# Gated causal attention layer followed by a gated convolution layer, 256 rows

A Trainium2 kernel in raw Bass, and a series of changes to it. Each change is traced through the code, then its result is given.

Five instruction streams run side by side and are ordered only by semaphores. Weights pass through rings: the sync engine loads units of two slices into `raw`, the scalar engine writes the high part `w_hi`, the vector engine (in places GpSimd) writes the remainder `w_lo`, and the tensor engine forms three products for each pair of column tile and row tile of a slice into the PSUM tensor `acc` and raises `w_used[slot]`; `rounds` gives the count to wait for in a ring of four. Four column groups give q, k, v and a gate, scaled by an inverse root mean square that comes from column squares summed on GpSimd and over partitions by the tensor engine. Masked softmax, gating, an output projection and a residual into `xrow` follow. The second half projects again, applies a gated unit, 31 taps, a layer norm and a gate, and ends with the last projection, residual and store.

## The inputs

The reference program's inputs, by name, type and shape:

~~~text
x: float32 [1, 256, 2048]
pre_norm_g: float32 [2, 2048]
post_norm_g: float32 [2, 2048]
attn_w_in: float32 [1, 2048, 8192]
attn_w_out: float32 [1, 2048, 2048]
conv_w_in: float32 [1, 2048, 6144]
conv_b_in: float32 [1, 4096]
conv_w_dw: float32 [1, 31, 2048]
conv_b_dw: float32 [1, 2048]
conv_ln_g: float32 [1, 2048]
conv_ln_b: float32 [1, 2048]
conv_w_out: float32 [1, 2048, 2048]
conv_b_out: float32 [1, 2048]
~~~

## The kernel

This version passes the check below. Parts that the changes do not touch are left out, as marked.

~~~python
import numpy as np
from contextlib import ExitStack
import concourse.bass as bass
from concourse import mybir
P = 128
SEQ = 256
D = 2048
MT = SEQ // P
KT = D // P
NCOL = 512
SL_K = 2
SLICES = KT // SL_K
RING = 4
LOADS = 4
G = 4
NG = D // NCOL
HALF = 64
TAPS = 31
PAD = TAPS - 1
UW = PAD + SEQ
SCALE = float(P) ** -0.5
RMS_EPS = 1e-6
LN_EPS = 1e-5
S_QKVZ = 0
S_OUT0 = S_QKVZ + 4 * NG * SLICES
S_AG = S_OUT0 + NG * SLICES
S_Z = S_AG + 2 * NG * SLICES
S_OUT1 = S_Z + NG * SLICES
V_PRE0, V_PRE1, V_BA, V_BG, V_BDW, V_LNG, V_LNB = range(0, 7 * KT, KT)
NPRE = 2 * KT
NVEC = 5 * KT
X_CHUNKS = ((0, 1), (1, 2), (2, 4), (4, 6), (6, 8), (8, 12), (12, KT))
COLUMN_SQUARES_AT = {10: (0, 1), 11: (2, 3), 12: (4, 5), 13: (6, 7)}
ROWS_LOAD_AT = 8
COLUMN_MEAN_AT = 10
EVICT_Q = 11
FIRST_EVICT_Q, FIRST_TURN_Q = 14, 17
ROOT_AT = 27
STAT_AT = 25
ROWS_AT = (7, 9, 11, 23)
LEAD = 2
SPLIT_AFTER = ((), (), (2,), (3,), (4, 5), (6,), (7, 8), (9,))
FINE = 2
STAGED = 4
OUT_PARTS = ([slice(c, c + NCOL) for c in range(0, D, NCOL)],
             [slice(512, 1024), slice(1024, 1536), slice(1536, 1856), slice(1856, D)])
POOL_PARTS = [slice(0, 256), slice(256, 512)]
BLK = 32
BIASED_AT = {(0, 20): 1, (1, 14): 2, (2, 9): 3, (3, 5): 4, (4, 2): 5, (4, 26): 6, (5, 22): 7}
GLU_AT = {(0, 25): 1, (1, 19): 2, (2, 14): 3, (3, 10): 4, (4, 7): 5, (5, 1): 6, (5, 27): 7}
# ... lines 51 to 54 left out
FINAL_AT = (0, 4, 8, 10)
SILU_AT = (1, 6)
# ... lines 57 to 60 left out
TURN_Q, TURN_K = 15, 24
SCORES_AT = 26
TURN_P, VALUES_AT, GATE_ROWS_AT, TURN_U, SPLIT_U = 2, 4, 7, 8, 13
def build(nc, x, x_cols, vectors, tap_cols, post_g, w_in0, w_out0, w_in1, b_in, w_out1, b_out,
          rope_cos, rope_sin, identity, causal, out):
    f32, f32r = mybir.dt.float32, mybir.dt.float32r
    ALU, ACT, AX = mybir.AluOpType, mybir.ActivationFunctionType, mybir.AxisListType
    ctx = ExitStack()
    with ctx:
        def sem(name):
            return ctx.enter_context(nc.semaphore(name))
        arena = ctx.enter_context(nc.sbuf_tensor("arena", [P, 207 * 256], f32))
        KB = 1024
# ... lines 74 to 86 left out
        A = 80 * KB
# ... lines 88 to 90 left out
        B = 112 * KB
# ... lines 92 to 119 left out
        C = 176 * KB
# ... lines 121 to 151 left out
        acc = ctx.enter_context(nc.psum_tensor("acc", [P, 2, MT, NCOL], f32))
        X = [ctx.enter_context(nc.psum_tensor(f"X{i}", [P, NCOL], f32)) for i in range(4)]
# ... lines 154 to 233 left out
        def conv_bank(e):
            return X[1 + e % 2]
        def out0_bank(n, m):
            return X[2 + m][:] if n == 2 else acc[:, n % 2, m]
        block = ctx.enter_context(nc.Block())
        def cols(w):
            return w.rearrange("(t p) n -> p t n", p=P)
        def rounds(first, it, per, s):
            in_loop = first == S_AG and not isinstance(it, int)
            shift = RING if in_loop or first + s >= S_AG + RING else 0
            return it * (per // RING) + (first + s - shift) // RING + 1
        def apart(first, it, s):
            return first == S_AG and isinstance(it, int) and it == 0 and s < RING
        def hi_of(first, it, s):
            return w_first[s][0][:] if apart(first, it, s) else w_hi[:, s % RING]
        def lo_of(first, it, s):
            return w_first[s][1][:] if apart(first, it, s) else w_lo[:, s % RING]
        def units(h, m):
            return SLICES + (RING * m + h + 1 if h < RING else RING + h + 1)
        def col_chunk(t):
            return next(i for i, (_, end) in enumerate(X_CHUNKS) if t < end)
        def units_T(h, m):
            return units(h, m) - SLICES
        def of_tile(t, even, pair, count):
            return (even, t // 2 + 1) if t % 2 == 0 else (pair, count)
        def of_tile_x(t, count):
            return (tile_xhi[t // 2], 1) if t % 2 == 0 else (xhi_ready, count)
        def loaded(first, it, per, s):
            n = it * (per // 2 // LOADS) + (first + s) // 2 // LOADS + 1
            if first == S_AG:
                return 16 * n + 16 * (n - S_AG // 2 // LOADS)
            return 16 * n + (16 * ((S_Z - S_AG) // 2 // LOADS) if first > S_AG else 0)
        @block.sync
        def _(sp):
            def load(first, it, per, j, w, col, k_group=None):
                u = first // 2 + j
                slot = u % LOADS
# ... lines 271 to 279 left out
            def w_load(n, first, last, done):
                k = 2 * SL_K * n
                sp.dma_start(raw[:, n, first:last + 1], wv[:, k + first:k + last + 1, 0:NCOL]).then_inc(done, 16)
            def col_load(i):
                a, b = X_CHUNKS[i]
                sp.dma_start(x_col[:, a:b], x_cols[:, a:b]).then_inc(col_in[i], 16)
# ... lines 286 to 306 left out
            for j in range(5, 16):
                load(S_QKVZ, 0, 32, j, w_in0[0], (j // 4) * D)
                if j == ROWS_LOAD_AT:
                    sp.dma_start(xrow[:], xv).then_inc(x_in, 16)
            with sp.Fori(1, NG) as g:
                for j in range(16):
                    load(S_QKVZ, g, 32, j, w_in0[0], g * NCOL + (j // 4) * D)
            for j in range(16):
                n, part = OUT0_ORDER[2 * j]
                load(S_OUT0, 0, 32, j, w_out0[0], n * NCOL, part // 2)
                if j == 3:
                    sp.wait_ge(w_used[RING - 1], rounds(S_OUT0, 0, 0, -1))
                    sp.dma_start(gpost0[:], post_g[0:1].to_broadcast([P, D])).then_inc(gpost0_in, 16)
            def pair_load(i, j):
                    u = S_AG // 2 + j
                    for r in (0, 1):
                        old = 2 * j + r - 2 * LOADS
                        if not isinstance(i, int):
                            sp.wait_ge(lo_ready[old % RING], rounds(S_AG, i, 16, old))
                        elif 0 <= old < RING:
                            sp.wait_ge(first_lo[old], 1)
                        else:
                            sp.wait_ge(lo_ready[old % RING], rounds(S_AG - 2 * LOADS, 0, 16, 2 * j + r))
                    kg = j % 4
                    for e in (0, 1):
# ... lines 332 to 335 left out
            for j in range(8):
                pair_load(0, j)
                if j == 6:
                    sp.wait_ge(w_used[RING - 1], rounds(S_OUT0, 0, 0, 4 * SLICES - 1))
                    sp.dma_start(brow[:], b_in[0:1].to_broadcast([P, 2 * D])).then_inc(bias_in, 16)
            with sp.Fori(1, NG) as i:
# ... lines 342 to 346 left out
            for j in range(16):
                n, part = OUT1_ORDER[2 * j]
                load(S_OUT1, 0, 32, j, w_out1[0], n * NCOL, part // 2)
                if j == 5:
                    sp.wait_ge(w_used[RING - 1], rounds(S_OUT1, 0, 0, -1))
                    sp.dma_start(gpost1[:], post_g[1:2].to_broadcast([P, D])).then_inc(bcast1_in, 16)
                    sp.dma_start(bout[:], b_out[0:1].to_broadcast([P, D])).then_inc(bcast1_in, 16)
            ov = out.rearrange("b (m p) n -> p (b m) n", p=P)
            def store(m, c, ready, count):
                sp.wait_ge(ready, count)
                sp.dma_start(ov[:, m, c], xrow[:, m, c]).then_inc(stored, 16)
# ... lines 358 to 368 left out
        def _(pe):
# ... lines 370 to 379 left out
            def slice_products(first, it, per, s, hi, lo, place=None, banks=None, pause=None):
                slot = s % RING
                block_no, part = place or (s // SLICES, s % SLICES)
                par = (first // SLICES + block_no) % 2
                pe.wait_ge(lo_ready[slot], rounds(first, it, per, s))
                order = [(i, m) for i in range(SL_K) for m in range(MT)]
                for n, (i, m) in enumerate(order):
                    k = SL_K * part + i
                    rows = slice(m * P, (m + 1) * P)
                    a = banks[m][:] if banks else acc[:, par, m]
                    nc.tensor.matmul(a, hi[:, k, rows], w_hi[:, slot, i], start=(k == 0), stop=False)
                    nc.tensor.matmul(a, hi[:, k, rows], w_lo[:, slot, i], start=False, stop=False)
                    last = nc.tensor.matmul(a, lo[:, k, rows], w_hi[:, slot, i], start=False,
                                            stop=(k == KT - 1 or n == pause))
                last.then_inc(w_used[slot], 1)
            def pair_T(rows, bank, tile):
                for i in range(2):
                    for m in range(MT):
                        last = nc.tensor.transpose(bank[:, i * SEQ + m * P:i * SEQ + (m + 1) * P],
                                                   rows[:, m, (tile + i) * P:(tile + i + 1) * P], ident[:])
                return last
            def row_T(h, m):
                pe.wait_ge(x1_ready[m], h + 1)
                for i in range(2):
                    last = nc.tensor.transpose(X[h % 4][:, i * SEQ + m * P:i * SEQ + (m + 1) * P],
                                               xrow[:, m, (2 * h + i) * P:(2 * h + i + 1) * P], ident[:])
                last.then_inc(xT_done, 1)
# ... lines 407 to 414 left out
            def input_T(h):
                for m in range(MT):
                    pe.wait_ge(x1_ready[m], h + 1)
                pe.wait_ge(xlo_ready, units(h - 4, 1))
                pair_T(xrow, X[h % 4], 2 * h).then_inc(xT_done, 1)
            def staged_products(h):
# ... lines 421 to 425 left out
                for p, (xs, ws, needs) in enumerate(passes):
                    for which, count in needs:
                        pe.wait_ge(which, count)
                    for i in range(SL_K):
                        k = SL_K * h + i
                        for m in range(MT):
                            last = nc.tensor.matmul(acc[:, 0, m], xs[:, k, m * P:(m + 1) * P],
                                                    ws[:, slot, i], start=(k == 0 and p == 0), stop=False)
                last.then_inc(w_used[slot], 1)
            def tile_products(t):
                slot = t // 2
# ... lines 437 to 446 left out
                if t % 2:
                    last.then_inc(w_used[slot], 1)
            def first_block():
                for t in range(2 * FINE):
                    tile_products(t)
                for h in range(FINE, SLICES):
                    if h < STAGED:
                        staged_products(h)
                    else:
                        pe.wait_ge(xlo_ready, h + 1)
                        slice_products(S_QKVZ, 0, 32, h, xT_hi, xT_lo)
            def column_mean():
                pe.wait_ge(col_sum, SLICES)
                for m in range(MT):
                    for i in range(2):
                        last = nc.tensor.matmul(X[0][:, 2 * m:2 * m + 2], sq_sum[:, i * SEQ + m * P:i * SEQ + (m + 1) * P],
                                                m_half, start=(i == 0), stop=(i == 1))
                last.then_inc(col_mean, 1)
            def keep_clock(n):
                for _ in range(n):
                    nc.tensor.matmul(acc[:, 0, 0], idle[:], idle[:].rearrange("p (o c) -> p o c", o=1)
                                     .to_broadcast([P, NCOL // P, P]), start=True, stop=True)
            pe.wait_ge(const_set, 1)
            keep_clock(8)
            first_block()
            def scores(g, h):
                s = X[h]
                nc.tensor.matmul(s[:, P:2 * P], qT[:, h, P:SEQ], kT[:, h, 0:P], start=True, stop=True)
                nc.tensor.matmul(s[:, 0:P], qT[:, h, 0:P], kT[:, h, 0:P], start=True, stop=True)
                nc.tensor.matmul(s[:, 2 * P:3 * P], qT[:, h, P:SEQ], kT[:, h, P:SEQ], start=True, stop=True
                                 ).then_inc(s_done, 1)
            def values(g):
                pe.wait_ge(pT_ready, G * (g + 1))
                pe.wait_ge(rows_out, 4 * g + 3)
                for h in range(G):
                    c = slice(h * P, (h + 1) * P)
                    nc.tensor.matmul(X[0][:, c], pT[:, h, 0:P], v_row[:, 0, c], start=True, stop=True)
                    nc.tensor.matmul(X[1][:, c], pT[:, h, P:2 * P], v_row[:, 0, c], start=True, stop=False)
                    last = nc.tensor.matmul(X[1][:, c], pT[:, h, 2 * P:3 * P], v_row[:, 1, c],
                                            start=False, stop=True)
                last.then_inc(pv_done, 1)
            def group(g, first):
                for s in range(SLICES if first else 0, 4 * SLICES):
                    if s % SLICES == 0 and not (first and s < 2 * SLICES):
                        pe.wait_ge(rows_out, 4 * g + s // SLICES - 1)
                    slice_products(S_QKVZ, g, 32, s, xT_hi, xT_lo)
                    if s == VALUES_AT and not first:
                        values(g - 1)
                    if s == COLUMN_MEAN_AT and first:
                        column_mean()
                    if s == SCORES_AT:
                        if not first:
                            pe.wait_ge(u_ready, g)
                        pe.wait_ge(qT_ready, 4 * (g + 1))
                        pe.wait_ge(kT_ready, 4 * (g + 1))
                        for h in range(G):
                            scores(g, h)
            group(0, True)
            with pe.Fori(1, NG) as g:
                group(g, False)
            for s in range(4 * SLICES):
# ... lines 508 to 512 left out
                if n == 0 and part % 2 == 0:
                    pe.wait_ge(ulo_ready, part // 2 + 1)
                if s < 4 * SLICES - RING:
                    slice_products(S_OUT0, 0, 0, s, uT_hi, uT_lo, (n, part), X[2:4] if n == 2 else None)
# ... lines 517 to 519 left out
            for s in last_slices:
                pe.wait_ge(lo_ready[s % RING], rounds(S_OUT0, 0, 0, s))
                last = row_products(S_OUT0, s, 0, uT_hi, uT_lo)
            last.then_inc(row0_done, 1)
            for s in last_slices:
                if s == last_slices[-1]:
# ... lines 526 to 528 left out
                    row_T(1, 0)
                row_products(S_OUT0, s, 1, uT_hi, uT_lo).then_inc(w_used[s % RING], 1)
            acc_free(20)
            def first_rows(h, m):
                pe.wait_ge(first_lo[h], 1)
                pe.wait_ge(xlo_ready, units(h, m))
                last = row_products(S_AG, h, m, xT_hi, xT_lo)
                if m:
                    last.then_inc(first_used[h], 1)
# ... lines 538 to 558 left out
            def conv_input_pair(h, buf, first):
                pe.wait_ge(glu_ready, h + 1)
                if not first:
                    pe.wait_ge(upad_ready, h)
                pair_T(ag_row[:, buf], X[0], 0).then_inc(agT_done, 1)
# ... lines 564 to 597 left out
            def last_gate_T():
                pe.wait_ge(rows_out, 28 + NG)
                for b in range(2):
                    last = pair_T(z_row1, X[2 + b], G * (NG - 1) + 2 * b)
                last.then_inc(zT_done, 1)
# ... lines 603 to 610 left out
                if s == STAT_AT:
                    statistics_wide()
            for s in range(4 * SLICES):
                n, part = OUT1_ORDER[s]
                if part == 0:
                    acc_free(32 + n)
                if n == 0 and part % 2 == 0:
                    pe.wait_ge(vlo_ready, part // 2 + 1)
                if s < 4 * SLICES - RING:
                    slice_products(S_OUT1, 0, 0, s, vT_hi, vT_lo, (n, part),
                                   pause=SL_K * MT - 1 if s == 4 * SLICES - RING - 1 else None)
                if s == 1:
                    last_gate_T()
            def last_products(m):
                for s in range(4 * SLICES - RING, 4 * SLICES):
                    slot = s % RING
                    pe.wait_ge(lo_ready[slot], rounds(S_OUT1, 0, 0, s))
                    for i in range(SL_K):
                        k = SL_K * (s % SLICES) + i
                        rows = slice(m * P, (m + 1) * P)
                        a = acc[:, 1, m]
                        nc.tensor.matmul(a, vT_hi[:, k, rows], w_hi[:, slot, i], start=False, stop=False, skip_group_check=m == 1)
                        nc.tensor.matmul(a, vT_hi[:, k, rows], w_lo[:, slot, i], start=False, stop=False, skip_group_check=m == 1)
                        last = nc.tensor.matmul(a, vT_lo[:, k, rows], w_hi[:, slot, i], start=False,
                                                stop=(k == KT - 1),
                                                skip_group_check=m == 1)
                return last
            last_products(0).then_inc(row0_done, 1)
            pe.wait_ge(biased_ready, 1)
            last_products(1).then_inc(row1_done, 1)
        @block.scalar
        def _(act):
            def high(first, it, per, s):
                u = first // 2 + s // 2
                slot = s % RING
                if isinstance(it, int) and first + it == 0 and s == 2:
                    act.wait_ge(half_in, 16)
                else:
# ... lines 649 to 654 left out
                if first or not isinstance(it, int) or it or s >= RING:
                    act.wait_ge(w_used[slot], rounds(first, it, per, s) - 1)
                nc.scalar.activation(w_hi[:, slot], raw[:, u % LOADS, 2 * half:2 * half + 2], ACT.Copy
                                     ).then_inc(hi_ready[slot], 1)
            def block_rows(first, it, per, s, dst, scale, func=ACT.Copy):
                act.wait_ge(w_used[RING - 1], rounds(first, it, per, s))
                par = ((first + s) // SLICES) % 2
                for m in range(MT):
                    last = nc.scalar.activation(dst[:, m], acc[:, par, m], func, scale=scale[:, m:m + 1])
                last.then_inc(rows_out, 1)
# ... lines 665 to 682 left out
            def column_high(h):
                act.wait_ge(col_in[col_chunk(2 * h)], 16)
                for t in (2 * h, 2 * h + 1):
                    last = nc.scalar.activation(xT_hi[:, t], x_col[:, t], ACT.Copy,
                                                scale=vec[:, V_PRE0 + t:V_PRE0 + t + 1])
                last.then_inc(xhi_ready, 1)
            def squares(junk, row, m, n, before):
                if before:
                    act.wait_ge(ssq_ready, before)
                nc.scalar.activation(junk, row, ACT.Square, accum_out=ssq[:, m, n:n + 1]).then_inc(ssq_ready, 1)
            act.dma_start(vec[:], vectors).then_inc(vec_in, 16)
            act.wait_ge(const_set, 2)
            nc.scalar.activation(small[:, 112:114], m_half, ACT.Copy)
            act.wait_ge(vec_in, 16)
            def tile_high(t):
                h, c = t // 2, t % 2
                if t:
                    act.wait_ge(col_in[col_chunk(t)], 16)
                    nc.scalar.activation(xT_hi[:, t], x_col[:, t], ACT.Copy, scale=vec[:, V_PRE0 + t:V_PRE0 + t + 1]
                                         ).then_inc(xhi_ready if c else tile_xhi[h], 1)
                if t == 2 * FINE - 1:
                    act.wait_ge(raw_ready[0], 16)
                else:
                    act.wait_ge(tile_in[t], 16)
                nc.scalar.activation(w_hi[:, h, c], raw[:, 0, t], ACT.Copy
                                     ).then_inc(hi_ready[h] if c else tile_whi, 1)
# ... lines 709 to 716 left out
            def column_squares(n):
                if n >= 2:
                    act.wait_ge(col_sum, n - 1)
                nc.scalar.activation(sq[n % 2][:], x_col[:, 2 * n:2 * n + 2].rearrange("p t r -> p (t r)"), ACT.Square
                                     ).then_inc(ssq_ready, 1)
            def heads_high(g):
                act.wait_ge(uT_ready, 4 * (g + 1))
                for b in range(2):
                    last = nc.scalar.activation(uT_hi[:, bass.ds(g * 4 + 2 * b, 2)], uT[:, 2 * b:2 * b + 2], ACT.Copy)
                last.then_inc(uhi_ready, 1)
            def group_end(s, g):
                if s == 3:
                    if not (isinstance(g, int) and g == 0):
                        act.wait_ge(u_ready, g)
                    block_rows(S_QKVZ, g, 32, 31, z_row, rms[0], ACT.Silu)
                if s == SPLIT_U:
                    heads_high(g)
# ... lines 734 to 741 left out
                last.then_inc(p_ready, 1)
            def group(g, first):
                for s in range(SLICES + LEAD if first else 0, 4 * SLICES):
                    high(S_QKVZ, g, 32, s)
                    if not first:
                        group_end(s, g - 1)
                    if first:
                        for n in COLUMN_SQUARES_AT.get(s, ()):
                            column_squares(n)
                    if s == (FIRST_EVICT_Q if first else EVICT_Q):
                        if first:
                            act.wait_ge(rms_ready, 1)
                        block_rows(S_QKVZ, g, 32, 7, q_row, rms[0])
                    if s == 19:
                        block_rows(S_QKVZ, g, 32, 15, k_row, rms[0])
                    if s == 27:
                        if not first:
                            act.wait_ge(pv_done, g)
                        block_rows(S_QKVZ, g, 32, 23, v_row, rms[0])
                    if s in (29, 30, 31):
                        exponentials(g, s - 29, first)
                    if s == 31:
                        exponentials(g, 3, first)
# ... lines 765 to 767 left out
            def out0_squares(n):
                for m in range(MT):
                    if n == NG - 1 and m == 0:
                        act.wait_ge(row0_done, 1)
                    else:
                        act.wait_ge(w_used[OUT0_LAST[n] % RING], rounds(S_OUT0, 0, 0, OUT0_LAST[n]))
                    squares(junk1[:], out0_bank(n, m), m, n, 8 + MT * n + m)
                    if n == NG - 1 and m == 0:
# ... lines 776 to 788 left out
            def row_squares(n, m):
                act.wait_ge(x1_ready[m], 2 * n + 2)
                squares(junk2[:], xrow[:, m, n * NCOL:(n + 1) * NCOL], m, n, 16 + NG * m + n)
# ... lines 792 to 815 left out
            def sigmoids(e):
                act.wait_ge(rows_out, 20 + e + 1)
                if e >= 2:
                    act.wait_ge(glu_ready, e - 1)
                nc.scalar.activation(sig[:, e % 2], ag_row[:, e % 2, :, SEQ:2 * SEQ], ACT.Sigmoid
                                     ).then_inc(sig_ready, 1)
# ... lines 822 to 844 left out
            def affine_silu(n):
                act.wait_ge(norm_ready, n + 1)
                for t in range(4 * n, 4 * n + 4):
                    last = nc.scalar.activation(cT[:, t], cT[:, t], ACT.Silu, scale=vec[:, V_LNG + t:V_LNG + t + 1],
                                                bias=vec[:, V_LNB + t:V_LNB + t + 1])
                last.then_inc(silu_ready, 1)
            def final_high(n):
                act.wait_ge(t_ready, n + 1)
                nc.scalar.activation(vT_hi[:, 4 * n:4 * n + 4], cT[:, 4 * n:4 * n + 4], ACT.Copy).then_inc(vhi_ready, 1)
            for s in range(4 * SLICES):
                high(S_Z, 0, 0, s)
# ... lines 856 to 870 left out
            def out1_squares(n):
                for m in range(MT):
                    if n == NG - 1 and m == 1:
                        act.wait_ge(row1_done, 1)
                        y = acc[:, 1, 1]
                    else:
# ... lines 877 to 879 left out
            def x1_to_banks():
                for n in range(1, NG):
                    nc.scalar.activation(X[n][:], xrow[:, 1, n * NCOL:(n + 1) * NCOL], ACT.Copy).then_inc(x1_copied, 1)
            def scaled_parts():
                act.wait_ge(rms_ready, 6)
                act.wait_ge(yg_ready, MT * (NG - 1))
                for c in POOL_PARTS:
                    nc.scalar.activation(yg1[:, 1, c], yg1[:, 1, c], ACT.Copy, scale=rms[3][:, 1:2]).then_inc(scaled, 1)
            for s in range(4 * SLICES):
                high(S_OUT1, 0, 0, s)
# ... lines 890 to 901 left out
        def _(dve):
            def low(first, it, per, s):
                u = first // 2 + s // 2
                slot = s % RING
                half = s % 2
                if apart(first, it, s):
                    dve.wait_ge(first_hi[s], 1)
                else:
                    dve.wait_ge(hi_ready[slot], rounds(first, it, per, s))
                nc.vector.tensor_tensor(lo_of(first, it, s), raw[:, u % LOADS, 2 * half:2 * half + 2],
                                        hi_of(first, it, s).bitcast(f32), ALU.subtract
                                        ).then_inc(first_lo[s] if apart(first, it, s) else lo_ready[slot], 1)
# ... lines 914 to 938 left out
            def mean_square(first):
                nc.vector.tensor_scalar(mean_sq, first, 1.0 / D, RMS_EPS, ALU.mult, ALU.add).then_inc(ms_ready, 1)
            def mean_of_parts(ready, count):
                dve.wait_ge(ssq_ready, ready)
                nc.vector.reduce_sum(mean_sum, ssq, AX.X).then_inc(sum_ready, 1)
                dve.wait_ge(sum_ready, count)
                mean_square(mean_sum)
# ... lines 946 to 971 left out
            dve.wait_ge(rope_in, 48)
            def column_mean():
                dve.wait_ge(col_mean, 1)
                sums = X[0][:, 0:2 * MT].rearrange("p (m c) -> p m c", c=2)[:, :, 0]
                nc.vector.tensor_scalar(mean_sq, sums, -2.0 / D, RMS_EPS, ALU.mult, ALU.add).then_inc(ms_ready, 1)
            def gate_outputs(g):
                dve.wait_ge(pv_done, g + 1)
# ... lines 979 to 989 left out
            def heads_low(g):
# ... lines 991 to 995 left out
                last.then_inc(ulo_ready, 1)
            def turn(dst, row, a, done):
                for b in range(4):
                    last = nc.vector.transpose(
                        dst[b * BLK:(b + 1) * BLK].rearrange("p h (m c) -> p m h c", m=MT)
                        [:, :, :, a * BLK:(a + 1) * BLK],
                        row[a * BLK:(a + 1) * BLK].rearrange("p m (h c) -> p m h c", h=G)
                        [:, :, :, b * BLK:(b + 1) * BLK])
                last.then_inc(done, 1)
# ... lines 1005 to 1012 left out
            def inverse_sums(g):
                dve.wait_ge(p_ready, G * (g + 1))
                nc.vector.reciprocal(small[:, 44:52], small[:, 36:44]).then_inc(inv_ready, 1)
            def turn_heads(a, g):
                if a == 0:
                    dve.wait_ge(u_ready, g + 1)
                    if not (isinstance(g, int) and g == 0):
                        dve.wait_ge(ulo_ready, g)
                turn(uT, u_row, a, uT_ready)
            def group_end(s, g):
                if s == TURN_P:
                    inverse_sums(g)
                if s in range(TURN_P, TURN_P + 4):
                    turn_probs(s - TURN_P)
                if s == GATE_ROWS_AT:
                    gate_outputs(g)
                if s in range(TURN_U, TURN_U + 4):
                    turn_heads(s - TURN_U, g)
                if s == SPLIT_U:
                    heads_low(g)
            def maxima(g, h):
                dve.wait_ge(s_done, G * g + h + 1)
                diagonal = X[h][:].rearrange("p (i t k) -> p i t k", i=2, t=2)[:, :, 0]
                nc.vector.tensor_tensor(diagonal, diagonal, mask[:].rearrange("p (i k) -> p i k", i=1)
                                        .to_broadcast([P, 2, P]), ALU.add).then_inc(masked, 1)
                dve.wait_ge(masked, G * g + h + 1)
                nc.vector.reduce_max(row_max[:, h, 0:1], X[h][:, 0:P], AX.X)
                nc.vector.reduce_max(row_max[:, h, 1:2], X[h][:, P:3 * P], AX.X).then_inc(max_ready, 1)
                dve.wait_ge(max_ready, G * g + h + 1)
                nc.vector.tensor_scalar(neg_max[:, h], row_max[:, h], -SCALE, None, ALU.mult
                                        ).then_inc(negmax_ready, 1)
            def group(g, first):
                for s in range(SLICES + LEAD if first else 0, 4 * SLICES):
                    low(S_QKVZ, g, 32, s)
                    if s == COLUMN_MEAN_AT + RING and first:
                        column_mean()
                    if not first:
                        group_end(s, g - 1)
                    turn_q = FIRST_TURN_Q if first else TURN_Q
                    if s in range(turn_q, turn_q + 4):
                        if s == turn_q:
                            dve.wait_ge(rope_step, 6 * g + 3)
                            if not first:
                                dve.wait_ge(s_done, G * g)
                        turn(qT, q_row, s - turn_q, qT_ready)
                    if s in range(TURN_K, TURN_K + 4):
                        if s == TURN_K:
                            dve.wait_ge(rope_step, 6 * g + 6)
                        turn(kT, k_row, s - TURN_K, kT_ready)
                    if s in (29, 30):
                        for h in (0, 1) if s == 29 else (2, 3):
                            maxima(g, h)
            group(0, True)
            with dve.Fori(1, NG) as g:
                group(g, False)
            def out0_rows(n, ms=(0, 1)):
                if n == 0:
                    dve.wait_ge(gpost0_in, 16)
                    dve.wait_ge(x_in, 16)
                for m in ms:
                    dve.wait_ge(ssq_ready, 8 + MT * n + m + 1)
                    c = slice(n * NCOL, (n + 1) * NCOL)
                    last = nc.vector.tensor_tensor(y0[:, m, c], out0_bank(n, m), gpost0[:, c], ALU.mult)
                    if m == 1:
                        last.then_inc(acc_read, 1)
            for s in range(4 * SLICES):
                low(S_OUT0, 0, 0, s)
                group_end(s, NG - 1)
# ... lines 1081 to 1084 left out
            low(S_AG, 0, 16, RING - 1)
            def mean_but_last(ready, count):
                dve.wait_ge(ssq_ready, ready)
                nc.vector.reduce_sum(mean_sum, ssq[:, :, 0:NG - 1], AX.X).then_inc(sum_ready, 1)
                dve.wait_ge(sum_ready, count)
                nc.vector.tensor_scalar(mean_part, mean_sum, 1.0 / D, RMS_EPS, ALU.mult, ALU.add
                                        ).then_inc(part_ready, 1)
            def mean_with_last(ready, part):
                dve.wait_ge(ssq_ready, ready)
                dve.wait_ge(part_ready, part)
                nc.vector.scalar_tensor_tensor(out=mean_sq, in0=ssq[:, :, NG - 1], scalar=1.0 / D, in1=mean_part,
                                               op0=ALU.mult, op1=ALU.add).then_inc(ms_ready, 1)
            mean_but_last(14, 1)
            def residual(c, r, y, done):
                for m in range(MT):
                    last = nc.vector.scalar_tensor_tensor(
                        out=xrow[:, m, c], in0=y[:, m, c], scalar=rms[r][:, m:m + 1], in1=xrow[:, m, c],
                        op0=ALU.mult, op1=ALU.add)
                last.then_inc(done, 1)
            def row_mean(m):
                dve.wait_ge(ssq_ready, 15 + m)
                dve.wait_ge(part_ready, 1)
# ... lines 1107 to 1109 left out
            def row_residual(m, hs):
                for h in hs:
                    c = slice(h * SEQ, (h + 1) * SEQ)
                    nc.vector.scalar_tensor_tensor(
                        out=xrow[:, m, c], in0=y0[:, m, c], scalar=rms[1][:, m:m + 1], in1=xrow[:, m, c],
                        op0=ALU.mult, op1=ALU.add).then_inc(x1_ready[m], 1)
            row_mean(0)
            out0_rows(NG - 1, (0,))
# ... lines 1118 to 1133 left out
            row_residual(1, (6, 7))
            row_low(2, 1)
            row_low(3, 1)
            for h in range(RING, SLICES):
                input_low(h)
            for m in range(MT):
                dve.wait_ge(x1_ready[m], SLICES)
            dve.wait_ge(first_used[RING - 1], 1)
            nc.vector.memset(u_pad[:, :, 0:PAD], 0.0).then_inc(pad_set, 1)
            mean_of_parts(24, 2)
            dve.wait_ge(pad_set, 1)
            def rows_biased(e):
                dve.wait_ge(w_used[RING - 1], rounds(S_AG, 0, 16, SLICES * e + SLICES - 1))
                if e == 0:
                    dve.wait_ge(rms_ready, 4)
                    dve.wait_ge(bias_in, 16)
                    dve.wait_ge(taps_in, 16)
                if e >= 2:
                    dve.wait_ge(agT_done, e - 1)
                b = brow[:].rearrange("p (h c) -> p h c", h=2)[:, :, e * SEQ:(e + 1) * SEQ]
                for m in range(MT):
                    last = nc.vector.scalar_tensor_tensor(
                        out=ag_row[:, e % 2, m].rearrange("p (h c) -> p h c", h=2),
                        in0=acc[:, (S_AG // SLICES + e) % 2, m].rearrange("p (h c) -> p h c", h=2),
                        scalar=rms[2][:, m:m + 1], in1=b, op0=ALU.mult, op1=ALU.add)
                last.then_inc(rows_out, 1)
            def glu(e):
                dve.wait_ge(sig_ready, e + 1)
                a = ag_row[:, e % 2, :, 0:SEQ]
                nc.vector.tensor_tensor(a, a, sig[:, e % 2], ALU.mult).then_inc(glu_ready, 1)
# ... lines 1164 to 1185 left out
            def row_stats(n):
                for m in range(MT):
# ... lines 1188 to 1190 left out
                    else:
                        dve.wait_ge(c_ready, MT * n + m + 1)
                        rows = c_row[:, m, n * NCOL:(n + 1) * NCOL]
                    nc.vector.bn_stats(bn[:, m, n], rows).then_inc(bn_ready, 1)
            def turn_gate(n, steps):
                if steps[0] == 0:
                    dve.wait_ge(rows_out, 28 + n + 1)
                for a in steps:
                    turn(zT[:, G * n:G * (n + 1)], z_row1[:, :, n * NCOL:(n + 1) * NCOL], a, z_turned)
# ... lines 1200 to 1207 left out
            dve.wait_ge(mv_ready, MT)
            nc.vector.tensor_scalar(var_eps, mv[:, :, 1], LN_EPS, None, ALU.add).then_inc(var_ready, 1)
            def normalise(n):
                wide = [X[1][:, i * SEQ:(i + 1) * SEQ].rearrange("p (o r) -> p o r", o=1).to_broadcast([P, 4, SEQ])
# ... lines 1212 to 1229 left out
            def final_low(n):
                dve.wait_ge(vhi_ready, n + 1)
                nc.vector.tensor_tensor(vT_lo[:, 4 * n:4 * n + 4], cT[:, 4 * n:4 * n + 4],
                                        vT_hi[:, 4 * n:4 * n + 4].bitcast(f32), ALU.subtract).then_inc(vlo_ready, 1)
            turn_gate(0, (2, 3))
            turn_gate(1, (0,))
# ... lines 1236 to 1243 left out
            normalise(3)
            final_low(1)
            turn_gate(2, range(4))
            gate(2)
            gate(3)
            final_low(2)
            final_low(3)
            def out1_biased(n, m):
                if n == NG - 1:
                    dve.wait_ge(row0_done, 2)
                else:
                    dve.wait_ge(w_used[OUT1_LAST[n] % RING], rounds(S_OUT1, 0, 0, OUT1_LAST[n]))
                if n == 0:
                    dve.wait_ge(bcast1_in, 32)
                c = slice(n * NCOL, (n + 1) * NCOL)
                nc.vector.tensor_tensor(y1[:, m, c], acc[:, n % 2, m], bout[:, c], ALU.add).then_inc(y_ready, 1)
            def out1_gained(n, m):
                dve.wait_ge(y_ready, MT * n + m + 1)
                c = slice(n * NCOL, (n + 1) * NCOL)
                nc.vector.tensor_tensor(yg1[:, m, c], y1[:, m, c], gpost1[:, c], ALU.mult).then_inc(yg_ready, 1)
            for s in range(OUT1_POOL, 4 * SLICES):
                low(S_OUT1, 0, 0, s)
                if s in (17, 19, 27):
                    n = (17, 19, 27).index(s)
                    for m in range(MT):
                        out1_biased(n, m)
                    for m in range(MT):
                        out1_gained(n, m)
            def bias_in_bank():
                s = 4 * SLICES - RING - 1
                dve.wait_ge(w_used[s % RING], rounds(S_OUT1, 0, 0, s))
                a = acc[:, 1, 1]
                nc.vector.tensor_tensor(a, a, bout[:, (NG - 1) * NCOL:D], ALU.add).then_inc(biased_ready, 1)
            bias_in_bank()
            mean_but_last(30, 3)
            out1_biased(NG - 1, 0)
            out1_gained(NG - 1, 0)
            def last_residual(m, c):
                nc.vector.scalar_tensor_tensor(
                    out=xrow[:, m, c], in0=yg1[:, m, c], scalar=rms[3][:, m:m + 1], in1=xrow[:, m, c],
                    op0=ALU.mult, op1=ALU.add).then_inc(o_ready, 1)
            def last_mean(ready, m):
                dve.wait_ge(ssq_ready, ready)
                dve.wait_ge(part_ready, 2)
# ... lines 1288 to 1300 left out
            for c in OUT_PARTS[1]:
                n = c.start // NCOL
                dve.wait_ge(x1_copied, n)
                nc.vector.scalar_tensor_tensor(
                    out=xrow[:, 1, c], in0=yg1[:, 1, c], scalar=rms[3][:, 1:2], in1=X[n][:, c.start - n * NCOL:c.stop - n * NCOL],
                    op0=ALU.mult, op1=ALU.add).then_inc(o_ready, 1)
        @block.gpsimd
        def _(pool):
            nc.gpsimd.memset(idle[:], 0.0).then_inc(const_set, 1)
            nc.gpsimd.memset(m_half, -0.5).then_inc(const_set, 1)
            pool.wait_ge(const_set, 2)
            def inverse_root(out_, in_, power, ready, count, done):
                pool.wait_ge(ready, count)
                nc.gpsimd.tensor_tensor(out_, in_, power, ALU.pow).then_inc(done, 1)
            for n in range(SLICES):
                pool.wait_ge(ssq_ready, n + 1)
                if n == 0:
                    nc.gpsimd.tensor_copy(sq_sum[:], sq[0][:]).then_inc(col_sum, 1)
                else:
                    pool.wait_ge(col_sum, n)
                    nc.gpsimd.tensor_tensor(sq_sum[:], sq_sum[:], sq[n % 2][:], ALU.add).then_inc(col_sum, 1)
            inverse_root(rms[0], mean_sq, m_half, ms_ready, 1, rms_ready)
            pool.wait_ge(rope_in, 48)
# ... lines 1324 to 1346 left out
            def low(first, it, per, s):
                u = first // 2 + s // 2
                slot = s % RING
                half = s % 2
                pool.wait_ge(hi_ready[slot], rounds(first, it, per, s))
                nc.gpsimd.tensor_tensor(w_lo[:, slot], raw[:, u % LOADS, 2 * half:2 * half + 2],
                                        w_hi[:, slot].bitcast(f32), ALU.subtract).then_inc(lo_ready[slot], 1)
            for m in range(MT):
                inverse_root(rms[1][:, m:m + 1], mean_sq[:, m:m + 1], m_half[:, m:m + 1], ms_ready, 2 + m, rms_ready)
# ... lines 1356 to 1371 left out
            for i, c in enumerate(POOL_PARTS):
                pool.wait_ge(scaled, i + 1)
                nc.gpsimd.tensor_tensor(xrow[:, 1, c], yg1[:, 1, c], xrow[:, 1, c], ALU.add).then_inc(pool_out, 1)
_ROPE_THETA = 10000.0
def kernel(x, pre_norm_g, post_norm_g, attn_w_in, attn_w_out, conv_w_in, conv_b_in, conv_w_dw, conv_b_dw,
# ... lines 1377 to 1395 left out
    for name, value in ins.items():
        a = np.ascontiguousarray(value)
        arrays[f"in_{name}"] = a
        args[name] = nc.dram_tensor(f"in_{name}", a.shape, mybir.dt.from_np(a.dtype), kind="ExternalInput").ap()
    args["out"] = nc.dram_tensor("out", (1, SEQ, D), mybir.dt.float32, kind="ExternalOutput").ap()
# ... lines 1401 to 1404 left out
~~~

## The check

Each version is built for the chip and then run in the instruction-level simulator with its race detector on. The run must end, and the outputs must be finite and agree with the reference within bounds. A version can fail by a data race (a PSUM bank conflict among them), a semaphore race, a deadlock, NaN or inf, wrong values, a read of memory that it has not written, or a refusal by the build. The simulator fills memory that was never written with NaN and refuses most reads of bytes that still belong to an earlier tile.

## Change 1, to the kernel above

~~~diff
--- before.py
+++ after.py
@@ -1044,7 +1044,7 @@
             def group(g, first):
                 for s in range(SLICES + LEAD if first else 0, 4 * SLICES):
                     low(S_QKVZ, g, 32, s)
-                    if s == COLUMN_MEAN_AT + RING and first:
+                    if s == COLUMN_MEAN_AT + LEAD and first:
                         column_mean()
                     if not first:
                         group_end(s, g - 1)
@@ -1068,7 +1068,6 @@
             def out0_rows(n, ms=(0, 1)):
                 if n == 0:
                     dve.wait_ge(gpost0_in, 16)
-                    dve.wait_ge(x_in, 16)
                 for m in ms:
                     dve.wait_ge(ssq_ready, 8 + MT * n + m + 1)
                     c = slice(n * NCOL, (n + 1) * NCOL)
~~~

The vector engine now calls `column_mean` for the first group two slices earlier, at `COLUMN_MEAN_AT + LEAD`, and `out0_rows` no longer waits on `x_in`. Two things are to be checked: whether `col_mean` can be incremented without any `low` that the vector engine issues after that wait, and whether every read or write of `xrow` in `row_residual` is still ordered after the load that increments `x_in`.

On the vector engine `COLUMN_MEAN_AT + LEAD` is 12, so `low` for slices 10, 11 and 12 precedes the wait on `col_mean`. The tensor engine runs its own `column_mean` after slice 10 and waits there for `col_sum` at 8, one count per square summed by GpSimd. The scalar engine issues squares 6 and 7 last, after `high` of slice 13. That `high` waits for `w_used[1]` at 3, the uses of slices 1, 5 and 9, and its load unit 6 takes the `raw` slot of unit 2, slices 4 and 5. The wait for `rms_ready` comes only at `FIRST_EVICT_Q`, 14. The chain needs no `low` past slice 10, so `col_mean` is raised.

The load of `xrow` is issued at `j == 8`, that of `gpost0` later on the same queue; both span 128 partitions, hence 16 engines. By the Trainium skill's page "DMA: Bandwidth & Descriptors", an engine's increment lands only after all its earlier writes. `out0_rows(0)` keeps `dve.wait_ge(gpost0_in, 16)`, and `row_residual` consumes its `y0` later in that queue. The order holds.

Verdict: it passes the check.

Result: the version passed the check.

## Change 2, on top of change 1

~~~diff
--- before.py
+++ after.py
@@ -30,11 +30,9 @@
 NPRE = 2 * KT
 NVEC = 5 * KT
 X_CHUNKS = ((0, 1), (1, 2), (2, 4), (4, 6), (6, 8), (8, 12), (12, KT))
-COLUMN_SQUARES_AT = {10: (0, 1), 11: (2, 3), 12: (4, 5), 13: (6, 7)}
+COLUMN_SQUARES_AT = {8: (0, 1), 9: (2, 3, 4), 10: (5, 6, 7)}
 ROWS_LOAD_AT = 8
-COLUMN_MEAN_AT = 10
-EVICT_Q = 11
-FIRST_EVICT_Q, FIRST_TURN_Q = 14, 17
+COLUMN_MEAN_AT = 9
 ROOT_AT = 27
 STAT_AT = 25
 ROWS_AT = (7, 9, 11, 23)
@@ -692,7 +690,7 @@
                 nc.scalar.activation(junk, row, ACT.Square, accum_out=ssq[:, m, n:n + 1]).then_inc(ssq_ready, 1)
             act.dma_start(vec[:], vectors).then_inc(vec_in, 16)
             act.wait_ge(const_set, 2)
-            nc.scalar.activation(small[:, 112:114], m_half, ACT.Copy)
+            nc.scalar.activation(idle[:, 0:2], m_half, ACT.Copy)
             act.wait_ge(vec_in, 16)
             def tile_high(t):
                 h, c = t // 2, t % 2
@@ -748,7 +746,7 @@
                     if first:
                         for n in COLUMN_SQUARES_AT.get(s, ()):
                             column_squares(n)
-                    if s == (FIRST_EVICT_Q if first else EVICT_Q):
+                    if s == 11:
                         if first:
                             act.wait_ge(rms_ready, 1)
                         block_rows(S_QKVZ, g, 32, 7, q_row, rms[0])
@@ -1048,13 +1046,12 @@
                         column_mean()
                     if not first:
                         group_end(s, g - 1)
-                    turn_q = FIRST_TURN_Q if first else TURN_Q
-                    if s in range(turn_q, turn_q + 4):
-                        if s == turn_q:
+                    if s in range(TURN_Q, TURN_Q + 4):
+                        if s == TURN_Q:
                             dve.wait_ge(rope_step, 6 * g + 3)
                             if not first:
                                 dve.wait_ge(s_done, G * g)
-                        turn(qT, q_row, s - turn_q, qT_ready)
+                        turn(qT, q_row, s - TURN_Q, qT_ready)
                     if s in range(TURN_K, TURN_K + 4):
                         if s == TURN_K:
                             dve.wait_ge(rope_step, 6 * g + 6)
~~~

The change moves the first group's column squares, column mean, q eviction and q turn to earlier slices, and points the scalar engine's early two-column copy at `idle`. Two things are to be checked: whether each key of `COLUMN_SQUARES_AT` is a slice that the scalar engine's `group(0, True)` visits, and whether the write to `idle[:, 0:2]` is ordered against the reads of `idle` in `keep_clock`.

The scalar engine's `group(0, True)` runs from `SLICES + LEAD`, which is 10, to 31. The keys are 8, 9 and 10, so the loop meets only key 10, which issues squares 5, 6 and 7. `column_squares(5)` first waits for `col_sum` at 4, while GpSimd's first sum waits for `ssq_ready` at 1, which that square would raise. Squares 0 to 4 have no call in this loop, and the two waits face each other.

That stall lies behind the first block; the other place is at the start. The memset of `idle` brings `const_set` to 1 and that of `m_half` brings it to 2. The tensor engine waits for 1, then `keep_clock(8)` issues eight products that read all of `idle[:]`. The scalar engine starts its load of `vec`, waits for 2 and writes `idle[:, 0:2]`.

This wait orders the write after the two memsets alone. Before this write the scalar engine waits for nothing from the tensor engine, so nothing orders the products' reads against the write: a data race on `idle`. Each product is a closed group that only keeps the array busy, so this race alone would spoil no result on a chip.

Verdict: it fails with a data race.

Result: the version failed with a data race.

~~~text
RaceCondition: Single-core race (core 0)
WRITE(idle_98) without proper synchronization with prior op READ(idle_98) which is PE instruction #8, but this WRITE is only synchronized with PE instructions through #0.
Prior Instruction I-624 :  PE Matmult out=[dt.float32@acc_set:[[2048, 128], [1, 512]]] in=[dt.bfloat16@idle_98_set:[[128, 128], [0, 4], [1, 128]], dt.bfloat16@idle_98_set:[[128, 128], [1, 128]]] start_tensor_calc=True stop_tensor_calc=True tile_size=(128, 128) tile_position=(0, 0) 
Current Instruction I-3466 : ACT Activation wait:S[const_set]>=2 out=[dt.bfloat16@idle_98_set:[[128, 128], [1, 2]]] in=[dt.float32@small_97_set+108:[[128, 128], [1, 2]], 0, 1, 0] func=ActivationFunctionType.Copy 
~~~

## Change 3, to the kernel above

~~~diff
--- before.py
+++ after.py
@@ -1094,7 +1094,7 @@
                 dve.wait_ge(part_ready, part)
                 nc.vector.scalar_tensor_tensor(out=mean_sq, in0=ssq[:, :, NG - 1], scalar=1.0 / D, in1=mean_part,
                                                op0=ALU.mult, op1=ALU.add).then_inc(ms_ready, 1)
-            mean_but_last(14, 1)
+            mean_but_last(14, 2)
             def residual(c, r, y, done):
                 for m in range(MT):
                     last = nc.vector.scalar_tensor_tensor(
@@ -1140,7 +1140,7 @@
                 dve.wait_ge(x1_ready[m], SLICES)
             dve.wait_ge(first_used[RING - 1], 1)
             nc.vector.memset(u_pad[:, :, 0:PAD], 0.0).then_inc(pad_set, 1)
-            mean_of_parts(24, 2)
+            mean_of_parts(24, 3)
             dve.wait_ge(pad_set, 1)
             def rows_biased(e):
                 dve.wait_ge(w_used[RING - 1], rounds(S_AG, 0, 16, SLICES * e + SLICES - 1))
@@ -1250,7 +1250,10 @@
             final_low(3)
             def out1_biased(n, m):
                 if n == NG - 1:
-                    dve.wait_ge(row0_done, 2)
+                    if m == 0:
+                        dve.wait_ge(row0_done, 2)
+                    else:
+                        dve.wait_ge(row1_done, 1)
                 else:
                     dve.wait_ge(w_used[OUT1_LAST[n] % RING], rounds(S_OUT1, 0, 0, OUT1_LAST[n]))
                 if n == 0:
@@ -1269,13 +1272,7 @@
                         out1_biased(n, m)
                     for m in range(MT):
                         out1_gained(n, m)
-            def bias_in_bank():
-                s = 4 * SLICES - RING - 1
-                dve.wait_ge(w_used[s % RING], rounds(S_OUT1, 0, 0, s))
-                a = acc[:, 1, 1]
-                nc.vector.tensor_tensor(a, a, bout[:, (NG - 1) * NCOL:D], ALU.add).then_inc(biased_ready, 1)
-            bias_in_bank()
-            mean_but_last(30, 3)
+            mean_but_last(30, 4)
             out1_biased(NG - 1, 0)
             out1_gained(NG - 1, 0)
             def last_residual(m, c):
~~~

The change removes `bias_in_bank`, adds a `row1_done` wait to `out1_biased` for the last block's second row tile, and raises by one the `sum_ready` counts of three mean calls. Two things are to be checked: whether `sum_ready` reaches each new count by the time it is awaited, and whether the tensor engine's wait on `biased_ready` before `last_products(1)` still has an increment to satisfy it.

`mean_of_parts` and `mean_but_last` each raise `sum_ready` by one with their `reduce_sum` and then wait for their count. The vector engine calls them in the order `mean_but_last(14, 2)`, `mean_of_parts(24, 3)`, `mean_but_last(30, 4)`. The first call brings the count to 1 and waits for 2. The increment that would make 2 belongs to `mean_of_parts(24, 3)`, which stands behind this wait on the same in-order engine, so the vector engine stops here.

Behind the wait stand `row_mean(0)`, `out0_rows(NG - 1, (0,))` and every `row_residual`, the instructions that raise `x1_ready`. `row_T(h, m)` waits for `x1_ready[m]` at `h + 1`; with `x1_ready[0]` at 0 the tensor engine stops at its first row transpose and raises no `xT_done`. The vector engine waits for a count that only its own later instruction raises, and the engines that need its results wait with it.

`biased_ready` was raised in the deleted `bias_in_bank`, yet `pe.wait_ge(biased_ready, 1)` remains before `last_products(1)`. That second deadlock belongs to the final projection, which the tensor engine reaches only past the row transposes, so the `sum_ready` stall is met first.

Verdict: it deadlocks.

Result: the version deadlocked.

~~~text
DeadlockException: Deadlock detected!
simulate(): machine quiescent with 42 timeline(s) still parked — deadlock:
  core 0 I-2014: parked on DeviceAcquire { device: Engine { engine: PE, component: WAIT_STAGE }, role: OTHER, parts: DeviceParts { mask: 65535, mode: 0 } }
  core 0 I-2014: parked on SemWait { wait: SyncWait { sync_type: semaphore, id: 177, ant_name: Some("x1_ready0"), wait_mode: sem_ge_imm, wait_value: Some(1), wait_reg: None }, receive_overhead_ns: 29 }
  core 0 I-2015: parked on DeviceAcquire { device: Engine { engine: PE, component: WAIT_STAGE }, role: OTHER, parts: DeviceParts { mask: 65535, mode: 0 } }
  core 0 I-2017: parked on DeviceAcquire { device: Engine { engine: PE, component: WAIT_STAGE }, role: OTHER, parts: DeviceParts { mask: 65535, mode: 0 } }
[cut]
~~~

## Change 4, to the kernel above

~~~diff
--- before.py
+++ after.py
@@ -1068,7 +1068,6 @@
             def out0_rows(n, ms=(0, 1)):
                 if n == 0:
                     dve.wait_ge(gpost0_in, 16)
-                    dve.wait_ge(x_in, 16)
                 for m in ms:
                     dve.wait_ge(ssq_ready, 8 + MT * n + m + 1)
                     c = slice(n * NCOL, (n + 1) * NCOL)
~~~

The change deletes the vector engine's wait on `x_in` at the start of `out0_rows(0)`, keeping the wait on `gpost0_in`. Two things are to be checked: whether a remaining wait orders the completed load of `xrow` before `row_residual` reads and overwrites it, and whether the `y0` products written by `out0_rows` touch no bytes that this load may still be writing.

The sync engine issues the load of `xrow` at `j == ROWS_LOAD_AT`, in the first group's loads. It issues the load of `gpost0` on the same queue only after `w_used[RING - 1]` has reached 32, the use of slice 127. Both access 128 partitions, and 16 divides 128, so each runs on all 16 DMA engines. The Trainium skill's page "DMA: Bandwidth & Descriptors" states that an engine's semaphore increment is strongly ordered and lands only after every earlier write from that engine. `dve.wait_ge(gpost0_in, 16)` collects all 16 such increments, so the data of `xrow` has landed too. `row_residual` takes columns 0 to 511 of `y0` from `out0_rows(0)` and comes after that wait on the vector engine, so its reads and writes of `xrow` are ordered.

The products go to `y0[:, m, c]` from `out0_bank(n, m)` and `gpost0[:, c]`. `row_residual` later takes `y0[:, m, c]` as `in0` and `xrow[:, m, c]` as `in1` of one instruction, so the two hold separate values in separate bytes. The products also follow the `gpost0_in` wait, when this load writes nothing more.

Verdict: it passes the check.

Result: the version passed the check.
